# A change to a kernel

A Trainium2 kernel in Tile for eight cores. Each change is traced through the code before it is run; then its result is given, and at the end why.

## The inputs

From the reference program:

~~~python
D_MODEL = 1024
BATCH = 1
SEQ = 256
DEPTH = 2
HEAD_DIM = 64
D_MIX = D_MODEL
NSA_HEADS = (D_MIX // 2) // HEAD_DIM
NSA_KV_HEADS = 2
NSA_GROUP = NSA_HEADS // NSA_KV_HEADS
CMP_LEN = 32
CMP_STRIDE = 16
CMP_HIDDEN = 256
SLC_BLOCK = 64
SLC_TOPK = 16
WINDOW = 512
WIN_BLOCK = 128
SEL_QBLOCK = 64
N_BRANCH = 3
CONV_CH = D_MIX // 4
CONV_K = 31
RET_HEADS = (D_MIX // 4) // HEAD_DIM
RET_CHUNK = 128
ROPE_BASE = 10000.0
D_FF = ((8 * D_MODEL // 3 + 255) // 256) * 256
N_EXPERTS = 8
TOP_K = 2
MOE_BLOCK = 256
NSA_Q_W = NSA_HEADS * HEAD_DIM
NSA_KV_W = NSA_KV_HEADS * HEAD_DIM
NSA_GATE_W = NSA_HEADS * N_BRANCH
RET_W = RET_HEADS * HEAD_DIM
IN_SPLITS = (NSA_Q_W, NSA_KV_W, NSA_KV_W, NSA_KV_W, NSA_KV_W, NSA_KV_W, NSA_KV_W, NSA_GATE_W, 2 * CONV_CH, RET_W, RET_W, RET_W, RET_W)
D_IN = NSA_Q_W + 6 * NSA_KV_W + NSA_GATE_W + 2 * CONV_CH + 4 * RET_W
NEG_INF = -1e30
FORCE_SCORE = 1e9
EPS = 1e-6
kernel_name = 'hybrid_nsa_conformer_retention_moe'
def setup_float32(seed: int = 0) -> dict:
    key = jax.random.key(0)
    ks = jax.random.split(key, 20)
    L = DEPTH
    ND = (DEPTH + 1) // 2
    NM = DEPTH // 2
    nrm = lambda k, shape, s: jax.random.normal(k, shape, jnp.float32) * s
    return {
        'x': nrm(ks[0], (BATCH, SEQ, D_MODEL), 1.0),
        'ln_attn': 1.0 + nrm(ks[1], (L, D_MODEL), 0.1),
        'w_in': nrm(ks[2], (L, D_MODEL, D_IN), D_MODEL ** -0.5),
        'cmp_pe': nrm(ks[3], (L, 2, CMP_LEN, HEAD_DIM), 0.1),
        'cmp_w1': nrm(ks[4], (L, 2, CMP_LEN * HEAD_DIM, CMP_HIDDEN), (CMP_LEN * HEAD_DIM) ** -0.5),
        'cmp_w2': nrm(ks[5], (L, 2, CMP_HIDDEN, HEAD_DIM), CMP_HIDDEN ** -0.5),
        'conv_w': nrm(ks[6], (L, CONV_K, CONV_CH), CONV_K ** -0.5),
        'conv_b': nrm(ks[7], (L, CONV_CH), 0.02),
        'conv_ln_g': 1.0 + nrm(ks[8], (L, CONV_CH), 0.1),
        'conv_ln_b': nrm(ks[9], (L, CONV_CH), 0.02),
        'conv_pw': nrm(ks[10], (L, CONV_CH, CONV_CH), CONV_CH ** -0.5),
        'ret_gn': 1.0 + nrm(ks[11], (L, RET_W), 0.1),
        'w_out': nrm(ks[12], (L, D_MIX, D_MODEL), D_MIX ** -0.5),
        'ln_ffn': 1.0 + nrm(ks[13], (L, D_MODEL), 0.1),
        'ffn_w13': nrm(ks[14], (ND, D_MODEL, 2 * D_FF), D_MODEL ** -0.5),
        'ffn_w2': nrm(ks[15], (ND, D_FF, D_MODEL), D_FF ** -0.5),
        'router': nrm(ks[16], (NM, D_MODEL, N_EXPERTS), D_MODEL ** -0.5),
        'moe_w13': nrm(ks[17], (NM, N_EXPERTS, D_MODEL, 2 * D_FF), D_MODEL ** -0.5),
        'moe_w2': nrm(ks[18], (NM, N_EXPERTS, D_FF, D_MODEL), D_FF ** -0.5),
        'ln_final': 1.0 + nrm(ks[19], (D_MODEL,), 0.1),
    }
def setup_float32(seed=0):
    import zlib
    import numpy as np
    out = dict(_drawn_inputs(seed))
    spreads = {}
    factors = {'conv_ln_b': 3.084}
    for name, (base, spread) in spreads.items():
        noise = np.random.default_rng([zlib.crc32(name.encode()), seed]).standard_normal(out[name].shape)
        drawn = base * np.exp(spread * noise) if base else spread * noise
        out[name] = __import__('jax').numpy.asarray(drawn.astype(out[name].dtype))
    for name, factor in factors.items():
        out[name] = (out[name] * factor).astype(out[name].dtype)
    return out
def setup_inputs():
    return {k: jnp.asarray(v).astype(jnp.bfloat16) for k, v in setup_float32(0).items()}
~~~

## The kernel

This version passes the check below. Parts that the changes do not touch are left out, as marked.

~~~python
import numpy as np
import ml_dtypes
import concourse.bass as bass
from concourse import mybir
BF = mybir.dt.bfloat16
F32 = mybir.dt.float32
F16 = mybir.dt.float16
U32 = mybir.dt.uint32
I32 = mybir.dt.int32
A = mybir.AluOpType
AF = mybir.ActivationFunctionType
X = mybir.AxisListType.X
# ... lines 13 to 22 left out
def _tables():
    bf = ml_dtypes.bfloat16
    i = np.arange(128)
    ident = np.eye(128, dtype=np.float32)
# ... lines 27 to 33 left out
    perm = ident[:, i ^ 32]
    iota = np.broadcast_to(np.arange(256, dtype=np.float32), (128, 256))
    valid = (i >= 31).astype(np.float32)[:, None]
    cb = np.concatenate([ident, causal, cmp.reshape(128, 32), upper, diag4, perm, iota, valid], axis=1).astype(bf)
# ... lines 38 to 41 left out
    rope = np.concatenate([np.tile(co, (4, 1)), np.concatenate([si, -si, si, -si], axis=0)], axis=1).astype(np.float16)
    lg = np.log1p(-np.exp2(-5.0 - np.arange(4, dtype=np.float64)))
    pc = np.zeros((8, 128, 384 + 8), np.float32)
    for c in range(8):
# ... lines 46 to 48 left out
        pc[c, :, 0:128] = d
        pc[c, :, 128:256] = cr
        pc[c, :, 256:384] = d
        pc[c, :, 384 + c] = 1.0
    return cb, rope, pc.astype(np.float16)
def kernel(tc, ins, outs):
# ... lines 55 to 69 left out
    with tc.sbuf_pool(name="const", bufs=1) as cpool, \
# ... lines 71 to 75 left out
        def psum(shape, name):
            return pp.tile(shape, F32, name=name, tag="ps")
# ... lines 78 to 95 left out
        V = Engine(nc.vector)
        S = Engine(nc.scalar)
        T = Engine(nc.tensor)
        mm = T.matmul
        def fresh():
            for e in (V, S, T):
                e.prev = None
        def behind(later, earlier):
            tc.add_manual_dep(later.ins, earlier.ins.name,
                              mybir.DependencyInfo(mybir.DependencyClass.NoSync, mybir.DependencyReason.DATA),
                              reason="order on one engine")
        def act(out, in_, func, **kw):
            return S.activation(out=out, in_=in_, func=func, **kw)
        nc.scalar.preload_act_table_set("natural_log_exp_and_others")
        ones_b = cpool.tile([128, 128], BF, name="ones_b")
        V.memset(ones_b[:], 1.0)
        ones_f = cpool.tile([128, 128], F32, name="ones_f")
        V.memset(ones_f[:], 1.0)
        ones_m = cpool.tile([128, 128], BF, name="ones_m")
        V.memset(ones_m[:], 1.0 / 256)
        epsn = cpool.tile([128, 2], F32, name="epsn")
        V.memset(epsn[:, 0:1], 1e-6)
        V.memset(epsn[:, 1:2], 1e-5)
        wz = cpool.tile([128, 512], F16, name="wz")
        V.memset(wz[:], 0.0)
        scr = cpool.tile([1, 8], F16, name="scr")
        V.memset(scr[:, bass.ds(pid_v, 1)], 0.0)
        xf = opool.tile([128, 2, 1024], BF, name="xf", offset=33344)
        for a in range(2):
            dma(out=xf[:, a, :], in_=ins["x"][0, 128 * a:128 * a + 128, :])
        cb = cpool.tile([128, 833], BF, name="cb")
        dma(out=cb[:], in_=cb_d[:, :])
        xs = cpool.tile([32, 1024], BF, name="xs")
        dma(out=xs[:], in_=ins["x"][0, bass.ds(pid * 32, 32), :])
        rows = cpool.tile([104, 128], BF, name="rows")
        dma(out=rows[0:16, :], in_=ins["ln_attn"].rearrange("l (k p) -> (l k) p", p=128))
        dma(out=rows[40:104, :], in_=ins["cmp_pe"].rearrange("l v (j r) d -> (l v j) (r d)", r=2))
        dma2(out=rows[16:32, :], in_=ins["ln_ffn"].rearrange("l (k p) -> (l k) p", p=128))
        dma2(out=rows[32:40, :], in_=ins["ln_final"].rearrange("(k p) -> k p", p=128))
        crows = cpool.tile([8, 128], BF, name="crows")
        for i, key in enumerate(("conv_ln_g", "conv_ln_b")):
            for l in range(2):
                for m in range(2):
                    j = 4 * i + 2 * l + m
                    dma2(out=crows[j:j + 1, :].rearrange("o (r q) -> o r q", r=8),
                         in_=ins[key][l:l + 1].rearrange("l (r m q) -> l m r q", m=2, q=16)[:, m])
# ... lines 142 to 148 left out
        valid = cb[:, 832:833]
        gates = []
        def after(*inst):
            gates[:] = inst
        def bulk(out, in_):
            i = dma(out=out, in_=in_)
            for g in gates:
                tc.add_manual_dep(i.ins, g.ins.name,
                                  mybir.DependencyInfo(mybir.DependencyClass.Sync, mybir.DependencyReason.DATA),
                                  reason="keep bulk loads out of the exchanges' way")
            return i
        def load_win(l):
            w = opool.tile([128, 8, 739], BF, name=f"win{l}", offset=(17408, 61440)[l])
            s = ins["w_in"][l].rearrange("(k p) n -> p k n", p=128)
            todo = [(512 + kv * 128 + grp * 64, 64, 256),
                    (pid * 64, 64, 0), (768 + grp * 64, 64, 64), (1024 + grp * 64, 64, 128),
                    (1304 + pid * 32, 32, 192), (1560 + pid * 32, 32, 224), (1280 + pid * 3, 3, 736),
                    (1816 + rh * 64, 64, 384), (2072 + rh * 64, 64, 448),
                    (896 + grp * 64, 64, 512), (1152 + grp * 64, 64, 576),
                    (2328 + rh * 64, 64, 640), (2584 + pid * 32, 32, 704)]
            def more(n):
                for c0, m, d0 in todo[:n]:
                    bulk(out=w[:, :, d0:d0 + m], in_=s[:, :, bass.ds(c0, m)])
                del todo[:n]
                return w
            return more
        cmps = {}
        def load_cmp(l, part=(0, 1)):
            if l not in cmps:
                cmps[l] = (opool.tile([128, 16, 128], BF, name=f"cw1_{l}", offset=(29248, 73280)[l]),
                           wpool.tile([128, 64], BF, name=f"cw2_{l}"))
            w, w2 = cmps[l]
            s = ins["cmp_w1"][l, bass.ds(kv, 1)].rearrange("v (j p) h -> p (v j) h", p=128)
            for n in part:
                bulk(out=w[:, 8 * n:8 * n + 8], in_=s[:, 8 * n:8 * n + 8, bass.ds(hid * 128, 128)])
                if n == 1:
                    bulk(out=w2[:], in_=ins["cmp_w2"][l, bass.ds(kv, 1), bass.ds(hid * 128, 128), :].rearrange("v h d -> (v h) d"))
            return w, w2
        posts = {}
        def load_post(l, n):
            if l not in posts:
                posts[l] = (opool.tile([96, 8, 1024], BF, name=f"wo{l}", offset=(45056, 17408)[l]),
                            opool.tile([128, 2, 1024], BF, name=f"wob{l}", offset=(38016, 33792)[l]))
            wo, wob = posts[l]
# ... lines 193 to 199 stand in the diff
        more0(1)
        cmp0 = load_cmp(0)
        more0(8)
        rope = cpool.tile([128, 2, 256], F16, name="rope")
        dma(out=rope[:].rearrange("p a t -> p (a t)"), in_=rp_d[:, :])
        win0 = more0(14)
        pc = cpool.tile([128, 392], F16, name="pc")
        dma(out=pc[:], in_=pc_d[bass.ds(pid, 1), :, :].rearrange("a p n -> (a p) n"))
        onehot = pc[:, 384:392]
        cwr = cpool.tile([64, 32], BF, name="cwr")
        gnb = cpool.tile([128, 2, 32], BF, name="gnb")
        dma2(out=cwr[0:62, :], in_=ins["conv_w"].rearrange("l t c -> (l t) c")[:, bass.ds(pid2 * 32, 32)])
        dma2(out=cwr[62:64, :], in_=ins["conv_b"][:, bass.ds(pid2 * 32, 32)])
        for l in range(2):
            dma2(out=gnb[:, l, :], in_=ins["ret_gn"][l:l + 1, bass.ds(pid2 * 32, 32)].to_broadcast([128, 32]))
        pwr = cpool.tile([128, 2, 2, 256], BF, name="pwr")
        pwn = cpool.tile([128, 2, 2, 256], BF, name="pwn")
        rt = cpool.tile([128, 8, 8], BF, name="rt")
        dma2(out=rt[:], in_=ins["router"][0].rearrange("(k p) e -> p k e", p=128))
        ffn = []
        def load_ffn(n):
            if not ffn:
                fw = opool.tile([128, 8 * 704 + 3 * 1024], BF, name="fw", offset=0)
                ffn[:] = [fw[:, 0:5632].rearrange("p (k n) -> p k n", k=8), fw[:, 5632:8704].rearrange("p (m n) -> p m n", m=3)]
            fw13, fw2 = ffn
            s13 = ins["ffn_w13"][0].rearrange("(k p) n -> p k n", p=128)
            if n < 2:
                bulk(out=fw13[:, :, 352 * n:352 * n + 352], in_=s13[:, :, bass.ds(2816 * n + pid * 352, 352)])
            else:
                bulk(out=fw2[:, 0:2, :], in_=ins["ffn_w2"][0, 0:256, :].rearrange("(m p) n -> p m n", p=128))
                bulk(out=fw2[0:96, 2, :], in_=ins["ffn_w2"][0, 256:352, :])
        ew13 = []
        e13 = ins["moe_w13"][0, 0].rearrange("(k p) n -> p k n", p=128)
        piece = [0]
        def load_ew13(n):
            h, end = piece[0], piece[0] + n
            while h < end:
                j, b, k = h // 8, h // 4 % 2, 2 * (h % 4)
                if h % 8 == 0:
                    ew13.append(wpool.tile([128, 2, 8, 256], BF, name=f"ew13_{j}") if j < 7 else
                                opool.tile([128, 2, 8, 256], BF, name=f"ew13_{j}", offset=45056 + 8192 * (j - 7)))
                m = 2 if h % 2 == 0 and h + 2 <= end else 1
                bulk(out=ew13[j][:, b, k:k + 2 * m], in_=e13[:, k:k + 2 * m, 2816 * b + 256 * j:2816 * b + 256 * j + 256])
                h += m
            piece[0] += n
        e2 = ins["moe_w2"][0, 0].rearrange("(m p) n -> p m n", p=128)
        ew2 = []
        def load_ew2():
            for u in range(4):
                t = opool.tile([128, 22, 256], BF, name=f"ew2_{u}", offset=11264 * u)
                for m in range(0, 22, 8):
                    n = min(8, 22 - m)
                    bulk(out=t[:, m:m + n, :], in_=e2[:, m:m + n, 256 * u:256 * u + 256])
                ew2.append(t)
        ident = cpool.tile([128, 128], F16, name="ident")
        V.tensor_copy(ident[:], ident_b)
# ... lines 256 to 261 left out
        colT = cpool.tile([128, 104], F32, name="colT")
# ... lines 263 to 265 left out
        peT = cpool.tile([128, 2, 16], BF, name="peT")
        V.tensor_copy(peT[:].unsqueeze(2), colT[:, 40:104].rearrange("p (l v j) -> p l v j", l=2, v=2)[:, :, bass.ds(kv_v, 1), :])
        lt = {}
        def conv_consts():
            rt32 = cpool.tile([128, 8, 8], F32, name="rt32")
            nc.gpsimd.tensor_copy(rt32[:], rt[:])
            cwT = cpool.tile([128, 18], F32, name="cwT")
# ... lines 273 to 277 left out
            def rest():
# ... lines 279 to 283 left out
                ccol = cpool.tile([128, 2, 8], F32, name="ccol")
                V.tensor_copy(ccol[:, 0, :], pcc[:])
                V.tensor_scalar(out=ccol[:, 1, :], in0=ccol[:, 0, :], scalar1=-1.0, scalar2=None, op0=A.mult)
                wd = []
                for l in range(2):
                    t = cpool.tile([128, 8, 32], BF, name=f"wd{l}")
                    (V, nc.gpsimd)[l].tensor_tensor(out=t[:], in0=diag4_b.unsqueeze(1).to_broadcast([128, 8, 32]),
                                                    in1=cwT[:, 8 * l:8 * l + 8].unsqueeze(2).to_broadcast([128, 8, 32]), op=A.mult)
# ... lines 292 to 311 left out
        def sync_dep(later, earlier):
            tc.add_manual_dep(later.ins, earlier.ins.name,
# ... lines 314 to 341 left out
        def exchange(src, dst, pattern):
            with tc.collective(replica_groups=G8, shared_outs=[dst], sems=1) as cc:
                inc = cc.remote_dma_broadcast_einops(dst, src, remote_sem=cc.sems[0], rearrange=pattern)
                cc.wait_inc(cc.sems[0], inc, acquire=[dst])
        def alltoall(src, dst):
            with tc.collective(replica_groups=G8, shared_outs=[dst], sems=1) as cc:
                inc = cc.remote_dma_broadcast_einops(dst, src, remote_sem=cc.sems[0], rearrange="R p S f -> S p R f")
                cc.wait_inc(cc.sems[0], inc, acquire=[dst])
        def all_tokens(h, name):
            ha = apool.tile([128, 8, 256], F16, name="ha_" + name, tag="ha")
            gather(h[:].rearrange("p k t -> p (k t)"), ha[:], "R p f -> S p R f")
# ... lines 353 to 357 left out
        def cmp_bias(l, cw1):
# ... lines 359 to 361 left out
            b = cpool.tile([128, 1], F32, name=f"peb{l}")
            V.tensor_copy(b[:], p[:])
            return b
        def mixer(l, xT, hv, hk, win, cmpw, post, peb, w):
# ... lines 366 to 378 left out
            S.copy(out=c2[0:64, 0:128], in_=pk[0][:])
            S.copy(out=c2[64:128, 0:127], in_=pk[0][:, 1:128])
# ... lines 381 to 384 left out
            def compress():
# ... lines 386 to 388 left out
                V.tensor_scalar(out=ch[:], in0=pch[:], scalar1=peb[:, 0:1], scalar2=None, op0=A.add)
            if l == 0:
                peb = cmp_bias(l, cw1)
# ... lines 392 to 400 left out
            if l == 1:
                S.copy(out=qT[:], in_=p1[0:64, :])
                S.copy(out=ksT[:], in_=p1[64:128, :])
                compress()
            act(ce[:], ch[:], AF.Exp, scale=-1.0)
            V.tensor_scalar(out=ce[:], in0=ce[:], scalar1=1.0, scalar2=None, op0=A.add)
            V.reciprocal(out=ce[:], in_=ce[:])
            ch16 = tpool.tile([128, 15], F16, name="ch16")
            V.tensor_tensor(out=ch16[:], in0=ch[:], in1=ce[:], op=A.mult)
            if l == 0:
                consts()
                S.copy(out=qT[:], in_=p1[0:64, :])
                S.copy(out=ksT[:], in_=p1[64:128, :])
            p2 = psum([128, 256], "p_2")
            proj(128, p2[:], 128)
            S.copy(out=kwT[:], in_=p2[0:64, :])
            ec = tpool.tile([32, 256], F32, name="ec")
            act(ec[:], p2[96:128, :], AF.Exp, scale=-1.0)
            act(ec[:], ec[:], AF.Ln, bias=ones_f[0:32, 0:1])
            act(ec[:], ec[:], AF.Exp, scale=-1.0)
            def keys():
                pck = psum([64, 80], "p_ck")
                mm(pck[:, 0:15], lhsT=cw2[:], rhs=ch16[:], start=True, stop=True)
                mm(pck[0:15, 16:80], lhsT=ch16[:], rhs=cw2[:], start=True, stop=True)
                cks = apool.tile([64, 80], F32, name=f"cks{l}", tag="cks")
                nc.gpsimd.memset(cks[:], 0.0)
                V.tensor_copy(cks[:, 0:15], pck[:, 0:15])
                cks_i = V.tensor_copy(cks[0:15, 16:80], pck[0:15, 16:80])
                ckr = apool.tile([64, 8, 80], F32, name=f"ckr{l}", tag="ckr")
                gather(cks[:], ckr[:], "R p f -> S p R f")
                w["cks"](cks_i)
                return ckr
            if l == 0:
                ckr = keys()
            p3 = psum([128, 256], "p_3")
# ... lines 436 to 447 stand in the diff
                mm(pB[:, 256 * b + 128:256 * b + 256], lhsT=ident_b, rhs=causal_b, start=False, stop=True)
            mx = tpool.tile([128, 2, 3], F32, name="mx")
            nmx = tpool.tile([128, 2, 3], F32, name="nmx")
            pr = tpool.tile([128, 800], F16, name="pr")
            sm = tpool.tile([128, 2, 3], F32, name="sm")
            def exps(segs):
                for src, c0, n, a, b in segs:
                    act(pr[:, c0:c0 + n], src, AF.Exp, scale=0.125, bias=nmx[:, a, b:b + 1], accum_out=sm[:, a, b:b + 1])
            V.reduce_max(out=mx[:, 0, 1:3], in_=pA[:].rearrange("p (b n) -> p b n", b=2), axis=X)
            V.tensor_scalar(out=nmx[:, 0, 1:3], in0=mx[:, 0, 1:3], scalar1=-0.125, scalar2=None, op0=A.mult)
# ... lines 458 to 460 left out
            V.tensor_tensor(out=hg[:], in0=p2[64:96, :], in1=ec[:], op=A.mult)
            for q in range(4):
                V.tensor_copy(hc[32 * q:32 * q + 32, 30 - q:286 - q], hg[:])
            V.reduce_max(out=mx[:, 1, 1:3], in_=pB[:].rearrange("p (b n) -> p b n", b=2), axis=X)
            V.tensor_scalar(out=nmx[:, 1, 1:3], in0=mx[:, 1, 1:3], scalar1=-0.125, scalar2=None, op0=A.mult)
            exps([(pA[:, 0:128], 0, 128, 0, 1), (pA[:, 128:256], 128, 128, 0, 2)])
            prr = psum([64, 2, 256], "p_rr")
            for i in range(2):
                mm(prr[:, i, :], lhsT=ident[:, 64 * i:64 * i + 64], rhs=rr[:, 0, :], start=True, stop=False)
                mm(prr[:, i, :], lhsT=perm_b[:, 64 * i:64 * i + 64], rhs=rr[:, 1, :], start=False, stop=True)
            rqk = apool.tile([64, 2, 256], F16, name=f"rqk{l}", tag="rqk")
# ... lines 472 to 482 stand in the diff
            cx = tpool.tile([32, 256], F16, name="cx")
            act(cx[:], pcv[:], AF.Identity, bias=lt["cwT"][0:32, 16 + l:17 + l])
            wt = tpool.tile([128, 2, 3], F32, name="wt")
            dg = tpool.tile([128, 2, 3, 128], F16, name="dg")
            def diag(a, b):
                V.tensor_scalar(out=dg[:, a, b, :], in0=ident[:], scalar1=wt[:, a, b:b + 1], scalar2=None, op0=A.mult)
            V.reciprocal(out=wt[:, :, 1:3], in_=sm[:, :, 1:3])
            mine = ckr[:, bass.ds(grp_v * 4, 4), :]
            kcT = tpool.tile([64, 15], F16, name="kcT")
            vc = tpool.tile([15, 64], F16, name="vc")
# ... lines 493 to 579 stand in the diff
            for b in range(2):
                mm(po[:, 128:256], lhsT=vv[:, 1, 64 * b:64 * b + 64], rhs=pt[:, b, 256:384], start=False, stop=False)
            mm(po[:], lhsT=vc[:], rhs=ptc[:], start=False, stop=True)
            of = apool.tile([96, 256], F16, name=f"of{l}", tag="of")
            of_i = S.copy(out=of[0:64, :], in_=po[:])
# ... lines 585 to 594 stand in the diff
            exchange(of[:].rearrange("p (s t) -> p s t", s=8), fr[:], "R p S f -> S p R f")
            w["of"](of_i, of2_i)
            if l == 0:
                pw_rest = pw_consts()
            warm(of_i, 2 if l == 0 else 3)
            z = tpool.tile([128, 3, 2, 32], F32, name="z")
            V.tensor_tensor(out=z[:, 0], in0=cd[:], in1=ls[:, 1:2, :].to_broadcast([128, 2, 32]), op=A.mult)
            ccol = lt["ccol"]
            for m in range(2):
                jg, jb = 2 * l + m, 4 + 2 * l + m
                act(z[:, 1, m, :], z[:, 0, m, :], AF.Exp, scale=ccol[:, 1, jg:jg + 1], bias=ccol[:, 1, jb:jb + 1])
                V.tensor_scalar(out=z[:, 2, m, :], in0=z[:, 0, m, :], scalar1=ccol[:, 0, jg:jg + 1],
                                scalar2=ccol[:, 0, jb:jb + 1], op0=A.mult, op1=A.add)
            if l == 0:
                pw_rest()
            V.tensor_scalar(out=z[:, 1], in0=z[:, 1], scalar1=1.0, scalar2=None, op0=A.add)
            V.reciprocal(out=z[:, 1], in_=z[:, 1])
            u16 = tpool.tile([128, 2, 32], F16, name="u16")
            V.tensor_tensor(out=u16[:], in0=z[:, 2], in1=z[:, 1], op=A.mult)
            wo, wob = post()
            py = psum([128, 8, 32], "p_y")
            def heads(ns):
# ... lines 617 to 630 stand in the diff
            xn = apool.tile([128, 8, 32], F32, name=f"xm{l}", tag="xB")
            V.tensor_tensor(out=xn[:], in0=xT[:], in1=py[:], op=A.add)
            placed[0] = False
            return xn
        def reduce_back(xT, srcs, yrs, parts, name, tag, landed=lambda: None, dve=None, ready=lambda: None):
            with tc.collective(replica_groups=G8, shared_outs=[t[:] for t in yrs], sems=2) as cc:
                ready()
                inc = [cc.remote_dma_broadcast_einops(t[:], s, remote_sem=sem, rearrange="R p S f -> S p R f")
# ... lines 639 to 643 left out
            for (a, b), yr in zip(parts, yrs):
                if dve:
                    placed[0] = True
                    t = tpool.tile([128, 7, 128], F16, name="ysum", tag="ls")
                    V.tensor_tensor(out=t[:, 0:4], in0=yr[:, 0:4, :], in1=yr[:, 4:8, :], op=A.add)
                    V.tensor_tensor(out=t[:, 4:6], in0=t[:, 0:2], in1=t[:, 2:4], op=A.add)
                    xv = xn[:, a:b, :].rearrange("p k t -> p (k t)")
                    V.tensor_tensor(out=t[:, 6], in0=t[:, 4], in1=t[:, 5], op=A.add)
                    V.tensor_tensor(out=xv, in0=xT[:, a:b, :].rearrange("p k t -> p (k t)"), in1=t[:, 6], op=A.add)
# ... lines 653 to 656 left out
                for r in range(8):
                    mm(p[:], lhsT=ident[:], rhs=yr[:, r, :], start=(r == 0), stop=(r == 7))
                V.tensor_tensor(out=xn[:, a:b, :].rearrange("p k t -> p (k t)"),
                                in0=xT[:, a:b, :].rearrange("p k t -> p (k t)"), in1=p[:], op=A.add)
            return xn
        def swiglu(pab, out, n):
            s = tpool.tile([128, 256], F32, name="sil", bufs=2)
            act(s[0:n, 0:pab.shape[2]], pab[:, 0, :], AF.Silu)
            return V.tensor_tensor(out=out, in0=s[0:n, 0:pab.shape[2]], in1=pab[:, 1, :], op=A.mult)
        warm(first, 3)
        ss = cpool.tile([128, 4], F32, name="ss")
        jk = apool.tile([128, 2, 1024], BF, name="jk", tag="ysrc")
        act(jk[:, 0, :], xf[:, 0, :], AF.Square, accum_out=ss[:, 0:1])
        V.scalar_tensor_tensor(out=jk[:, 1, :], in0=xf[:, 1, :], scalar=1.0, in1=xf[:, 1, :], op0=A.mult, op1=A.mult,
# ... lines 671 to 673 left out
        V.tensor_scalar(out=xr[:, 0, :], in0=xf[:, 0, :], scalar1=ss[:, 2:3], scalar2=None, op0=A.mult)
        act(xr[:, 1, :], xf[:, 1, :], AF.Copy, scale=ss[:, 3:4])
        hk = apool.tile([128, 8, 256], F16, name="hk_0", tag="hk")
        for k2 in range(4):
            p = psum([128, 2, 256], "p_t0")
            for u in range(2):
                for a in range(2):
                    k = 2 * k2 + u
                    mm(p[:, u, 128 * a:128 * a + 128], lhsT=xr[:, a, 128 * k:128 * k + 128], rhs=ident[:], start=True, stop=True)
            for u in range(2):
                k = 2 * k2 + u
                if u == 0:
                    act(hk[:, k, :], p[:, u, :], AF.Copy, scale=colT[:, k:k + 1])
                else:
                    V.tensor_scalar(out=hk[:, k, :], in0=p[:, u, :], scalar1=colT[:, k:k + 1], scalar2=None, op0=A.mult)
        ld = {}
# ... lines 690 to 693 left out
        def load_some(n):
            def go(*i):
                after(*i)
                load_ew13(n)
            return go
        def cks0(i):
# ... lines 700 to 729 stand in the diff
            p = psum([128, 2, 256], "p_f")
            for b in range(2):
                for k in range(8):
                    m_ = mm(v3(p[0:n, b, :]), lhsT=fw13[:, k, 352 * b + 128 * i:352 * b + 128 * i + n], rhs=kview(ha, k),
                            start=(k == 0), stop=(k == 7))
            m_ = swiglu(p[0:n], fa[0:n, i, :], n)
        ysrc = apool.tile([128, 2, 8, 4, 32], F16, name="ysrc0", tag="ysrc")
        for n2 in range(4):
# ... lines 738 to 740 left out
                for i, kk in ((0, 128), (1, 128), (2, 96)):
                    last = mm(p[:, u, :], lhsT=fw2[0:kk, i, 128 * n:128 * n + 128], rhs=fa[0:kk, i, :], start=(i == 0), stop=(i == 2))
            eng = S.copy if n2 % 2 == 0 else V.tensor_copy
            y_i = eng(out=ysrc[:, n2 // 2, :, 2 * (n2 % 2):2 * (n2 % 2) + 2, :].rearrange("p s u t -> p u s t"),
                      in_=p[:].rearrange("p u (s t) -> p u s t", s=8))
# ... lines 746 to 752 stand in the diff
        xT = reduce_back(xT, [ysrc[:, u].rearrange("p s n t -> p s (n t)") for u in range(2)], yrs, ((0, 4), (4, 8)), "xr_0", "xA")
        h = norm(xT, colT[:, 8:16], "a1")
        ha = all_tokens(h, "a1")
        hk1 = apool.tile([128, 8, 256], F16, name="hk_1", tag="hk")
        for k in range(8):
# ... lines 758 to 769 stand in the diff
        gcol = colT[:, 24:32].unsqueeze(2).to_broadcast([128, 8, 32])
        placed[0] = True
        act(sq[:], xT[:], AF.Square)
        V.tensor_tensor(out=xg[:], in0=xT[:], in1=gcol, op=A.mult)
        V.tensor_copy(h[:], xg[:])
# ... lines 775 to 786 left out
        for u in range(2):
            p = psum([48, 512], "p_tr")
            for a, n in ((0, 32), (1, 16)):
                for k in range(4):
                    i = mm(p[32 * a:32 * a + n, 128 * k:128 * k + 128], lhsT=h[:, 4 * u + k, 16 * a:16 * a + n], rhs=ident[:], start=True, stop=True)
            ptr.append(p)
# ... lines 793 to 800 left out
        V.tensor_scalar(out=lg[:], in0=plg[:], scalar1=rf1[:, 1:2], scalar2=None, op0=A.mult)
        V.max(out=m1[:], in_=lg[:])
        V.tensor_tensor(out=gt[:, 0:1], in0=m1[:, 1:2], in1=m1[:, 0:1], op=A.subtract)
        act(gt[:, 1:2], gt[:, 0:1], AF.Exp)
        V.max_index(out=i1[:], in_max=m1[:], in_values=lg[:])
        V.tensor_scalar(out=gt[:, 2:3], in0=gt[:, 1:2], scalar1=1.0, scalar2=None, op0=A.add)
        V.tensor_copy(f1[:], i1[:, 0:2])
        V.reciprocal(out=gt[:, 2:3], in_=gt[:, 2:3])
        V.tensor_tensor(out=gt[:, 3:4], in0=gt[:, 1:2], in1=gt[:, 2:3], op=A.mult)
        for j in range(2):
            V.tensor_scalar(out=oh[:, j, :], in0=iota[0:48, 0:8], scalar1=f1[:, j:j + 1], scalar2=gt[:, 2 + j:3 + j],
                            op0=A.is_equal, op1=A.mult)
        for a in range(2):
            gs_i = V.tensor_tensor(out=gs[:, a, :], in0=oh[32 * a:32 * a + 16, 0, :], in1=oh[32 * a:32 * a + 16, 1, :], op=A.add)
        for u in range(2):
            h_i = act(hs[:, 512 * u:512 * u + 512], ptr[u][:], AF.Copy, scale=rf1[:, 1:2])
# ... lines 817 to 820 left out
        with tc.collective(replica_groups=G8, shared_outs=[hx[:], gx[:]], sems=3) as cc:
            sent = [(hx[:, 0, :], hs[0:16, :]), (gx[:].rearrange("q a d -> q (a d)"), gs[:].rearrange("q a d -> q (a d)")),
                    (hx[:, 1, :], hs[32:48, :])]
            inc = [cc.remote_dma_broadcast_einops(o, s, remote_sem=sem, repeat="R q f -> S (R q) f")
# ... lines 825 to 827 left out
        ms = apool.tile([128, 2], BF, name="ms")
        ge = apool.tile([128, 2], F32, name="ge")
        mine = gx[:, :, bass.ds(pid_v, 1)].rearrange("p a o -> p (a o)")
        V.tensor_scalar(out=ms[:], in0=mine, scalar1=0.0, scalar2=None, op0=A.is_gt)
        after(gs_i)
        load_ew13(88 - piece[0])
# ... lines 834 to 844 left out
        def pick(base, n, tag):
# ... lines 846 to 849 left out
            for a in range(2):
                V.tensor_scalar(out=sel[:, a, :], in0=iota[:, base:base + n], scalar1=pos[:, a:a + 1], scalar2=ms32[:, a:a + 1],
                                op0=A.is_equal, op1=A.mult)
            for a in range(2):
                V.tensor_scalar(out=selg[:, a, :], in0=iota[:, base:base + n], scalar1=pos[:, a:a + 1], scalar2=ge[:, a:a + 1],
                                op0=A.is_equal, op1=A.mult)
# ... lines 856 to 934 left out
        yeb = [tpool.tile([N1, n, 128], F16, name=f"ye_{n}", tag=t) for n, t in ((6, "pr"), (2, "rr"))]
# ... lines 936 to 938 left out
        for n in range(0, 8, 2):
            def mid(m):
                for u in range(2 if n else 0):
                    if m == 0:
                        yes.append(turned(n - 2 + u, yTs[u]))
                    elif m == 8:
                        scatter(n - 2 + u)
# ... lines 946 to 999 left out
        with tc.collective(replica_groups=G8, shared_outs=[oas[0][:], oas[1][:]], sems=2) as cc:
            inc = [cc.remote_dma_broadcast_einops(oas[u][:], oss[u][:], remote_sem=cc.sems[u], repeat="R p f -> S p R f")
# ... lines 1002 to 1006 left out
~~~

## The check

Each version is built for the chip and then run in the instruction-level simulator with its race detector on. The run must end, and the outputs must be finite and agree with the reference within bounds. A version can fail by a data race, a semaphore race, a deadlock, NaN or inf, wrong values, a read of memory that it has not written, or a refusal by the build. The simulator fills memory that was never written with NaN and refuses most reads of bytes that still belong to an earlier tile. Tile gives a tile its slot at its first write; tiles of one tag take their slots in the order in which the code first writes them, while other ready work may be reordered; a deadlock over slots is found when the kernel is built.

## Change 1, to the kernel above

~~~diff
--- before.py
+++ after.py
@@ -193,7 +193,9 @@
             if n == 0:
                 bulk(out=wob[:], in_=ins["w_out"][l, 512:768, :].rearrange("(m p) n -> p m n", p=128))
             elif n == 1:
-                bulk(out=wo[0:64], in_=ins["w_out"][l, 0:512, :].rearrange("(r p) n -> p r n", p=64))
+                bulk(out=wo[0:64, 0:4], in_=ins["w_out"][l, 0:256, :].rearrange("(r p) n -> p r n", p=64))
+            elif n == 2:
+                bulk(out=wo[0:64, 4:8], in_=ins["w_out"][l, 256:512, :].rearrange("(r p) n -> p r n", p=64))
             else:
                 bulk(out=wo[64:96], in_=ins["w_out"][l, 768:1024, :].rearrange("(r p) n -> p r n", p=32))
         more0 = load_win(0)
@@ -436,12 +438,12 @@
             proj(384, p3[:], 128)
             rr = tpool.tile([128, 2, 256], F16, name="rr")
             V.tensor_tensor(out=rr[:], in0=p3[:].unsqueeze(1).to_broadcast([128, 2, 256]), in1=rope[:], op=A.mult)
+            if l == 1:
+                ckr = keys()
             pA = psum([128, 256], "p_A")
             for b, kT in ((0, ksT), (1, kwT)):
                 mm(pA[:, 128 * b:128 * b + 128], lhsT=ident_b, rhs=causal_b, start=True, stop=False)
                 mm(pA[:, 128 * b:128 * b + 128], lhsT=qT[:, 0:128], rhs=kT[:, 0:128], start=False, stop=True)
-            if l == 1:
-                ckr = keys()
             pB = psum([128, 512], "p_B")
             for b, kT in ((0, ksT), (1, kwT)):
                 mm(pB[:, 256 * b:256 * b + 256], lhsT=qT[:, 128:256], rhs=kT[:], start=True, stop=False)
@@ -472,11 +474,18 @@
             S.copy(out=rqk[:], in_=prr[:])
             exps([(pB[:, 0:256], 256, 256, 1, 1), (pB[:, 256:512], 512, 256, 1, 2)])
             p4 = psum([128, 2, 227], "p_4")
-            def proj4(a):
+            def proj4(a, mid=lambda: None):
                 for k in range(8):
+                    if k == 6:
+                        mid()
                     i = mm(p4[:, a, :], lhsT=hk(k, a), rhs=win[:, k, 512:739], start=(k == 0), stop=(k == 7))
                 return i
             proj4(0)
+            prs = psum([128, 384], "p_rs")
+            mm(prs[:, 0:256], lhsT=rqk[:, 1, 0:128], rhs=rqk[:, 0, :], start=True, stop=True)
+            mm(prs[:, 256:384], lhsT=rqk[:, 1, 128:256], rhs=rqk[:, 0, 128:256], start=True, stop=True)
+            rpt = tpool.tile([128, 384], F16, name="rpt")
+            V.tensor_tensor(out=rpt[:], in0=prs[:], in1=pc[:, 0:384], op=A.mult)
             pcv = psum([32, 256], "p_cv")
             for i in range(8):
                 cv_i = mm(pcv[:], lhsT=lt["wd"][l][:, i, :], rhs=hc[:, 4 * i:4 * i + 256], start=(i == 0), stop=(i == 7))
@@ -493,87 +502,79 @@
             V.tensor_tensor(out=kcT[:], in0=mine[:, 0, 0:15], in1=mine[:, 1, 0:15], op=A.add)
             V.tensor_tensor(out=vc[:], in0=mine[0:15, 2, 16:80], in1=mine[0:15, 3, 16:80], op=A.add)
             w["cv"](cv_i)
-            proj4(1)
+            pc2 = []
+            def taps():
+                pc2.append(psum([16, 2, 256], "p_c2"))
+                for m in range(2):
+                    mm(pc2[0][:, m, :], lhsT=ident[0:32, 16 * m:16 * m + 16], rhs=cx[:], start=True, stop=True)
+            proj4(1, taps)
+            csr = apool.tile([16, 8, 2, 32], F16, name=f"csr{l}", tag="csr")
+            csr_i = S.copy(out=csr[:].rearrange("q s m t -> q m s t"), in_=pc2[0][:].rearrange("q m (s t) -> q m s t", s=8))
+            cvr = apool.tile([128, 64], F16, name=f"cvr{l}", tag="cvr")
+            exchange(csr[:].rearrange("q s m t -> q s (m t)"), cvr[:], "R q S f -> S (R q) f")
+            w["csr"](csr_i)
             pC = psum([128, 2, 16], "p_C")
             for a in range(2):
                 mm(pC[:, a, 0:15], lhsT=ident_b, rhs=cmpm_b[:, 16 * a:16 * a + 15], start=True, stop=False)
                 mm(pC[:, a, 0:15], lhsT=qT[:, 128 * a:128 * a + 128], rhs=kcT[:], start=False, stop=True)
-            prs = psum([128, 384], "p_rs")
-            mm(prs[:, 0:256], lhsT=rqk[:, 1, 0:128], rhs=rqk[:, 0, :], start=True, stop=True)
-            mm(prs[:, 256:384], lhsT=rqk[:, 1, 128:256], rhs=rqk[:, 0, 128:256], start=True, stop=True)
-            pc2 = psum([16, 2, 256], "p_c2")
-            for m in range(2):
-                mm(pc2[:, m, :], lhsT=ident[0:32, 16 * m:16 * m + 16], rhs=cx[:], start=True, stop=True)
-            vv = apool.tile([128, 2, 192], F16, name=f"vv{l}", tag="vv")
-            S.copy(out=vv[:], in_=p4[:, :, 0:192])
             eg = tpool.tile([128, 2, 35], F32, name="eg")
             act(eg[:], p4[:, :, 192:227], AF.Exp, scale=-1.0)
-            csr = apool.tile([16, 8, 2, 32], F16, name=f"csr{l}", tag="csr")
-            csr_i = S.copy(out=csr[:].rearrange("q s m t -> q m s t"), in_=pc2[:].rearrange("q m (s t) -> q m s t", s=8))
-            cvr = apool.tile([128, 64], F16, name=f"cvr{l}", tag="cvr")
-            exchange(csr[:].rearrange("q s m t -> q s (m t)"), cvr[:], "R q S f -> S (R q) f")
-            w["csr"](csr_i)
-            V.reduce_max(out=mx[:, :, 0], in_=pC[:, :, 0:15], axis=X)
-            V.tensor_scalar(out=nmx[:, :, 0], in0=mx[:, :, 0], scalar1=-0.125, scalar2=None, op0=A.mult)
-            exps([(pC[:, 0, 0:15], 768, 15, 0, 0), (pC[:, 1, 0:15], 784, 15, 1, 0)])
-            V.tensor_scalar(out=eg[:], in0=eg[:], scalar1=1.0, scalar2=None, op0=A.add)
-            V.reciprocal(out=eg[:], in_=eg[:])
-            V.tensor_tensor(out=wt[:, :, 1:3], in0=wt[:, :, 1:3], in1=eg[:, :, 33:35], op=A.mult)
-            for a in range(2):
-                diag(a, 1)
-                act(dg[:, a, 2, :], ident[:], AF.Copy, scale=wt[:, a, 2:3])
-            rpt = tpool.tile([128, 384], F16, name="rpt")
-            V.tensor_tensor(out=rpt[:], in0=prs[:], in1=pc[:, 0:384], op=A.mult)
-            sg = tpool.tile([128, 2, 32], F32, name="sg")
-            V.tensor_tensor(out=sg[:], in0=eg[:, :, 0:32], in1=p4[:, :, 192:224], op=A.mult)
+            sgp = tpool.tile([128, 2, 32], F32, name="sgp")
+            nc.gpsimd.tensor_scalar(out=sgp[:], in0=eg[:, :, 0:32], scalar1=1.0, scalar2=-1.0, op0=A.add, op1=A.pow)
+            nc.gpsimd.tensor_tensor(out=sgp[:], in0=sgp[:], in1=gnb[:, l, :].unsqueeze(1).to_broadcast([128, 2, 32]), op=A.mult)
+            vv = apool.tile([128, 2, 192], F16, name=f"vv{l}", tag="vv")
+            V.tensor_copy(vv[:], p4[:, :, 0:192])
             pro = psum([128, 2, 64], "p_ro")
             mm(pro[:, 0, :], lhsT=rpt[:, 0:128], rhs=vv[:, 0, 128:192], start=True, stop=True)
             mm(pro[:, 1, :], lhsT=rpt[:, 128:256], rhs=vv[:, 0, 128:192], start=True, stop=False)
             mm(pro[:, 1, :], lhsT=rpt[:, 256:384], rhs=vv[:, 1, 128:192], start=False, stop=True)
-            V.tensor_tensor(out=eg[:, 0, 32:33], in0=eg[:, 0, 32:33], in1=valid, op=A.mult)
-            V.reciprocal(out=wt[:, :, 0], in_=sm[:, :, 0])
-            V.tensor_tensor(out=wt[:, :, 0], in0=wt[:, :, 0], in1=eg[:, :, 32], op=A.mult)
-            for a in range(2):
-                diag(a, 0)
+            V.reduce_max(out=mx[:, :, 0], in_=pC[:, :, 0:15], axis=X)
+            V.tensor_scalar(out=nmx[:, :, 0], in0=mx[:, :, 0], scalar1=-0.125, scalar2=None, op0=A.mult)
+            exps([(pC[:, 0, 0:15], 768, 15, 0, 0), (pC[:, 1, 0:15], 784, 15, 1, 0)])
+            eb = eg[:, :, 32:35]
+            V.tensor_scalar(out=eb, in0=eb, scalar1=1.0, scalar2=None, op0=A.add)
+            V.reciprocal(out=eb, in_=eb)
+            V.tensor_tensor(out=wt[:, :, 1:3], in0=wt[:, :, 1:3], in1=eg[:, :, 33:35], op=A.mult)
+            pt = apool.tile([128, 2, 384], F16, name=f"pt{l}", tag="pt")
+            pT = []
+            for b in range(2):
+                diag(0, b + 1)
+                diag(1, b + 1)
+                t = psum([128, 384], "p_T")
+                mm(t[:, 0:128], lhsT=pr[:, 128 * b:128 * b + 128], rhs=dg[:, 0, b + 1, :], start=True, stop=True)
+                mm(t[:, 128:256], lhsT=pr[:, 256 + 256 * b:384 + 256 * b], rhs=dg[:, 1, b + 1, :], start=True, stop=True)
+                t_i = mm(t[:, 256:384], lhsT=pr[:, 384 + 256 * b:512 + 256 * b], rhs=dg[:, 1, b + 1, :], start=True, stop=True)
+                pT.append(t)
+            w["T"](t_i)
             st = tpool.tile([128, 2, 6], F32, name="st")
             mv = tpool.tile([128, 2, 2], F32, name="mv")
             for a in range(2):
                 V.bn_stats(out=st[:, a, :], in_=pro[:, a, :])
             for a in range(2):
                 V.bn_aggr(out=mv[:, a, :], in_=st[:, a, :])
-            V.tensor_tensor(out=sg[:], in0=sg[:], in1=gnb[:, l, :].unsqueeze(1).to_broadcast([128, 2, 32]), op=A.mult)
-            pt = apool.tile([128, 2, 384], F16, name=f"pt{l}", tag="pt")
-            pT = []
-            for b in range(2):
-                t = psum([128, 384], "p_T")
-                mm(t[:, 0:128], lhsT=pr[:, 128 * b:128 * b + 128], rhs=dg[:, 0, b + 1, :], start=True, stop=True)
-                mm(t[:, 128:256], lhsT=pr[:, 256 + 256 * b:384 + 256 * b], rhs=dg[:, 1, b + 1, :], start=True, stop=True)
-                t_i = mm(t[:, 256:384], lhsT=pr[:, 384 + 256 * b:512 + 256 * b], rhs=dg[:, 1, b + 1, :], start=True, stop=True)
-                pT.append(t)
-            w["T"](t_i)
+            V.tensor_tensor(out=eg[:, 0, 32:33], in0=eg[:, 0, 32:33], in1=valid, op=A.mult)
+            V.reciprocal(out=wt[:, :, 0], in_=sm[:, :, 0])
+            V.tensor_tensor(out=wt[:, :, 0], in0=wt[:, :, 0], in1=eg[:, :, 32], op=A.mult)
+            for a in range(2):
+                diag(a, 0)
+            pmu = psum([128, 32], "p_mu")
             pTc = psum([15, 256], "p_Tc")
             for a in range(2):
                 mm(pTc[:, 128 * a:128 * a + 128], lhsT=pr[:, 768 + 16 * a:783 + 16 * a], rhs=dg[:, a, 0, :], start=True, stop=True)
-            pmu = psum([128, 32], "p_mu")
-            for m in range(2):
-                mm(pmu[:], lhsT=ones_m[:], rhs=cvr[:, 32 * m:32 * m + 32], start=(m == 0), stop=(m == 1))
             S.copy(out=pt[:, 0, :], in_=pT[0][:])
             S.copy(out=pt[:, 1, :], in_=pT[1][:])
             rs = tpool.tile([128, 2, 2], F32, name="rs")
             rstd_of(rs[:, 1, :], mv[:, :, 1], 1.0, epsn[:, 1:2], rs[:, 0, :])
             ptc = tpool.tile([15, 256], F16, name="ptc")
             S.copy(out=ptc[:], in_=pTc[:])
+            sg = tpool.tile([128, 2, 32], F32, name="sg")
+            V.tensor_tensor(out=sg[:], in0=p4[:, :, 192:224], in1=sgp[:], op=A.mult)
             ro = tpool.tile([128, 2, 32], F32, name="ro")
             ro16 = tpool.tile([128, 2, 32], F16, name="ro16")
             for a in range(2):
                 V.tensor_scalar(out=ro[:, a, :], in0=pro[:, a, bass.ds(par_v * 32, 32)], scalar1=mv[:, a, 0:1], scalar2=rs[:, 1, a:a + 1],
                                 op0=A.subtract, op1=A.mult)
             V.tensor_tensor(out=ro16[:], in0=ro[:], in1=sg[:], op=A.mult)
-            cd = tpool.tile([128, 2, 32], F32, name="cd")
-            V.tensor_tensor(out=cd[:], in0=cvr[:].rearrange("p (m t) -> p m t", m=2),
-                            in1=pmu[:].unsqueeze(1).to_broadcast([128, 2, 32]), op=A.subtract)
-            cq = tpool.tile([128, 2, 32], BF, name="cq")
-            act(cq[:], cd[:], AF.Square)
             po = psum([64, 256], "p_o")
             for b in range(2):
                 mm(po[:], lhsT=vv[:, 0, 64 * b:64 * b + 64], rhs=pt[:, b, 0:256], start=(b == 0), stop=False)
@@ -585,10 +586,17 @@
             prt = psum([32, 256], "p_rt")
             for a in range(2):
                 mm(prt[:, 128 * a:128 * a + 128], lhsT=ro16[:, a, :], rhs=ident[:], start=True, stop=True)
+            of2_i = V.tensor_copy(of[64:96, :], prt[:])
+            for m in range(2):
+                mm(pmu[:], lhsT=ones_m[:], rhs=cvr[:, 32 * m:32 * m + 32], start=(m == 0), stop=(m == 1))
+            cd = tpool.tile([128, 2, 32], F32, name="cd")
+            V.tensor_tensor(out=cd[:], in0=cvr[:].rearrange("p (m t) -> p m t", m=2),
+                            in1=pmu[:].unsqueeze(1).to_broadcast([128, 2, 32]), op=A.subtract)
+            cq = tpool.tile([128, 2, 32], BF, name="cq")
+            act(cq[:], cd[:], AF.Square)
             pva = psum([128, 32], "p_va")
             for m in range(2):
                 mm(pva[:], lhsT=ones_m[:], rhs=cq[:, m, :], start=(m == 0), stop=(m == 1))
-            of2_i = V.tensor_copy(of[64:96, :], prt[:])
             ls = tpool.tile([128, 2, 32], F32, name="lns")
             rstd_of(ls[:, 1, :], pva[:], 1.0, epsn[:, 1:2], ls[:, 0, :])
             fr = apool.tile([96, 8, 32], F16, name=f"fr{l}", tag="fr")
@@ -617,14 +625,14 @@
                 for n in ns:
                     for r in range(8):
                         mm(py[:, n, :], lhsT=wo[:, r, 128 * n:128 * n + 128], rhs=fr[:, r, :], start=(n + r == 0), stop=False)
-            heads(range(3))
+            heads(range(7))
             ppw = psum([128, 2, 32], "p_pw")
             for j in range(2):
                 for m in range(2):
                     mm(ppw[:, j, :], lhsT=pwr[:, l, m, 128 * j:128 * j + 128], rhs=u16[:, m, :], start=(m == 0), stop=(m == 1))
             t16 = tpool.tile([128, 2, 32], F16, name="t16")
             V.tensor_copy(t16[:], ppw[:])
-            heads(range(3, 8))
+            heads(range(7, 8))
             for n in range(8):
                 for j in range(2):
                     mm(py[:, n, :], lhsT=wob[:, j, 128 * n:128 * n + 128], rhs=t16[:, j, :], start=False, stop=(n + j == 8))
@@ -700,30 +708,27 @@
             after(i)
             load_post(0, 0)
             bulk(out=pwn[:], in_=ins["conv_pw"].rearrange("l (j p) n -> p l j n", p=128))
-            load_ffn(0)
+            load_post(0, 1)
         def cv0(i):
             after(i)
-            load_post(0, 2)
+            load_post(0, 3)
         def csr0(i):
             after(i)
-            load_post(0, 1)
-        def t0(i):
-            after(i)
-            load_cmp(1, (0,))
+            load_post(0, 2)
         def of0(*i):
             after(*i)
-            load_ffn(1)
-            load_ffn(2)
-            load_cmp(1, (1,))
+            for n in range(3):
+                load_ffn(n)
         def hv0(out, k, a=None):
             return (out, hk[:, k, :]) if a is None else (out, hk[:, k, 128 * a:128 * a + 128])
         xT = mixer(0, xT, hv0, lambda k, a: hk[:, k, 128 * a:128 * a + 128], win0, cmp0, lambda: posts[0], None,
-                   {"cks": cks0, "cv": cv0, "csr": csr0, "T": t0, "of": of0})
+                   {"cks": cks0, "cv": cv0, "csr": csr0, "T": lambda i: None, "of": of0})
         fw13, fw2 = ffn
         h = norm(xT, colT[:, 16:24], "f0")
         after(hl[0])
-        win1 = load_win(1)(13)
-        load_ew13(4)
+        load_cmp(1, (0, 1))
+        more1 = load_win(1)
+        more1(10)
         ha = all_tokens(h, "f0")
         fa = apool.tile([128, 3, 256], F16, name="fa")
         for i, n in ((0, 128), (1, 128), (2, 96)):
@@ -746,7 +751,8 @@
             if n2 == 2:
                 tables("natural_log_exp_and_others", y_i)
         after(y_i)
-        load_ew13(9)
+        win1 = more1(3)
+        load_ew13(4)
         ld["peb"] = cmp_bias(1, cmps[1][0])
         warm(last, 4)
         yrs = [apool.tile([128, 8, 128], F16, name=f"yr_0{u}", tag=("hk", "ckr")[u]) for u in range(2)]
@@ -758,12 +764,11 @@
             eng = (nc.gpsimd, V)[k % 2]
             eng.tensor_copy(v3(hk1[:, k, :]), kview(ha, k))
         after(hl[0])
-        load_post(1, 0)
-        load_post(1, 1)
-        load_post(1, 2)
+        for n in range(4):
+            load_post(1, n)
         load_ew13(3)
         xT = mixer(1, xT, hv1, lambda k, a: hk1[:, k, 128 * a:128 * a + 128], win1, cmps[1], lambda: posts[1],
-                   ld["peb"], {"cks": load_some(7), "cv": load_some(6), "csr": load_some(5), "T": load_some(6), "of": load_some(20)})
+                   ld["peb"], {"cks": load_some(7), "cv": load_some(6), "csr": load_some(5), "T": load_some(2), "of": load_some(20)})
         sq = tpool.tile([128, 8, 32], BF, name="sq")
         xg = tpool.tile([128, 8, 32], F32, name="xg")
         h = apool.tile([128, 8, 32], F16, name="h_f1", tag="h")
~~~

### Trace

1. The diff, in order.
- `load_post`: `wo[0:64]` is split into `0:4` (n=1) and `4:8` (n=2); rows 64:96 move to the `else`, n=3.
- Layer 1's `keys()` moves ahead of `pA`; PSUM tag "ps".
- `proj4` gains `mid`, called at k=6. `prs`/`rpt` move to just after `proj4(0)`.
- `taps` writes `pc2` inside `proj4(1)`. `csr` and its exchange come earlier, and `pC` comes after them.
- `sgp` is new, on GpSimd. `vv` goes from S to V. `eg` is finished only in columns 32:35. `pro`, the `pT` loop, `diag` and `sg` change order.
- `pmu` is declared early but written after `prt`; `cd`, `cq`, `pva` follow it.
- `heads` is split 7/1 instead of 3/5.
- Weight loads move: `load_ffn`, `load_cmp(1)`, `load_win(1)`, `load_post`, and the `load_ew13` counts.

2. Are all `wo` bytes written? n=1 takes w_out rows 0:256 as r=0..3, p=64. n=2 takes rows 256:512 as r=4..7. n=3 takes rows 768:1024 as r=0..7, p=32, into partitions 64:96. n=0 takes rows 512:768 into `wob`. Layer 0 calls 0 and 1 in `cks0`, 3 in `cv0`, 2 in `csr0`; layer 1 runs `range(4)`. Each of the four pieces is loaded once per layer, before `heads` reads `wo`.

3. `load_win(1)`: `todo` holds 13 entries. `more1(10)` issues ten and deletes them; `win1 = more1(3)` issues the last three and returns the same `w`. `load_cmp(1, (0, 1))` writes both halves of cw1 and `w2`. `cmp_bias(1, cmps[1][0])` comes later in the code, so the writes precede the reads.

4. Do the overlays by offset still hold? `fw` is 8704*2 = 17408 bytes at 0..17408. `win0` starts at 17408 and ends at 29232. `wo0` is 45056..61440, `win1` 61440..73264, `cw1_1` 73280..77376. None of the delayed loads overlaps another tile of that phase. `fw13, fw2 = ffn` follows mixer 0, in which `of0` runs all of `load_ffn(0..2)`, so `ffn` is filled.

5. `load_ew13`: the totals are 4, 7, then +7=14, +6=20, +5=25, +2=27, +20=47, then `88 - piece[0]` = 41 reaching 88. An append needs h to land on every multiple of 8. From 4: h=4 (m=2), 6 (m=1, since 8>7). From 7: m=1, h=8 appends. 14, 16 (append), 18; 20, 22, 24 (append, m=1); 25 and 26 with m=1; 27 with m=1, 28, 30, 32 and so on; 46 with m=1; 47 with m=1; 48 appends; the pairs go on to 86. A pair begins at even h, so k is 0 or 4 and k+4 stays within 8. Eleven tiles result, every piece loaded once. j=7, the first to overlay `wo0`, now begins later (h=56, after the mixer), and j=9 on `win1` likewise.

6. `taps` in the middle of an open group: `p4` is 2*227*4 = 1816 bytes, one bank. At k=6 of a=1 the group is open; `pc2` is another tile, and live tiles never share a bank. The Trainium skill's PSUM page says that `first_mm` clears only the bank holding its output. So the `start=True` of `pc2` leaves p4's bits alone, and k=6,7 accumulate. The `start=True` at a=1, k=0 clears bits in p4's bank, but a=0 is complete by then and its data stays.

7. Can `taps` deadlock? It needs `cx`, a ScalarE read of `pcv`, whose matmuls come before `proj4(1)`. ScalarE work ahead of `cx` (`exps` on pA/pB, the `rqk` copy) depends on earlier matmuls and on earlier VectorE work (`nmx`, `rr`), none of which needs `proj4(1)`. There is no wait on k=6 or 7, so no cycle.

8. PSUM slots, by first write: p_2, (p_ck), p_3, p_A, p_B, p_rr, p_4, p_rs, p_cv, p_c2, p_C, p_ro, p_T, p_T, p_Tc, p_o, p_rt, p_mu, p_va. For layer 1, p_ck falls between p_3 and p_A. `pmu` is declared before `pTc` but takes no slot until after `prt`. The pool's `bufs` is left out. Suppose eight: p_4 to the second p_T fill eight, and `pTc` takes a released slot, such as p_rs's after `rpt`. Does p_4 block anyone? Its last reader is `sg`, on V, needing only `sgp` and p4. Even if `pTc` had to wait for p_4, `sg` depends on no `pTc` result: `ptc` is read off by ScalarE, after the `rstd_of` on `mv`. For `po`, `prt`, `pmu`, `pva` the earlier readers `cx`, `csr`, `exps` on pC and `ro` all precede or are independent of them. No slot cycle is visible.

9. Layer 1's `keys()` earlier: `pck` needs `ch16` and `cw2`, both made above `p2`. `ckr` is read at `mine`, below. The exchange order remains cks, csr, of on every core.

10. `rpt` needs `prs`, which needs `rqk`, copied before `proj4(0)`; `pc` is loaded at the start. `pro` reads `rpt` and `vv`, both written above it. `pro[:, 1]` begins with `start=True` after slice 0 is done and adds once with `start=False`; correct.

11. `vv` on VectorE reads p4 while ScalarE's `eg` exp reads the same bank. The PSUM page warns that even two reads by different engines in one bank and quadrant collide. Does anything order them? Both go through Tile, which serializes a same-bank pair of two engines within one tensor. Closed.

12. `sgp`: GpSimd reads `eg[:, :, 0:32]`, an SBUF tile, so the rule against PSUM is respected; `gnb` is SBUF as well, and p4 is multiplied later by V. The value is (1+e^-x)^-1 * gn, and `sg` multiplies by x: the same product as before. V changes only `eg[:, :, 32:35]`, disjoint from GpSimd's columns. The second GpSimd instruction reads what the first wrote, partition by partition on the same core, and is tracked as a dependency. Is `A.pow` legal as op1 on GpSimd? The Trainium skill does not say; no printed line uses it. This stays a small open risk of a refusal. The tile adds 2*32*4 = 256 bytes; growth is small.

13. Order of the gates: `wt[:, :, 1:3]` is the reciprocal of `sm`, then is multiplied by `eg[:, :, 33:35]` after `eb` is inverted, then `diag(0,b+1)` and `diag(1,b+1)` write each `dg` block that the three matmuls of that b read. For b=0 these are dg[:,0,1] and dg[:,1,1]; for b=1, index 2. Index 0 follows `sm[:, :, 0]`, which `exps` on pC wrote, and the valid mask on column 32. `pTc` reads pr 768:783 and 784:799, both written.

14. `pmu` to `cd` to `cq` to `pva` to `ls` keeps its chain, and `cvr` is acquired by the earlier exchange. The waits that go with `csr` moved with the block: `exchange` is used whole. `of2_i` is assigned before `w["of"](of_i, of2_i)`.

15. `heads(range(7))` then `range(7, 8)`: only n=0, r=0 carries `start=True`. `ppw` is in another bank. n=7 is written first by r=0 with clear bits, so it overwrites, then adds. The `wob` loop follows with stop at n+j==8, that is n=7, j=1. Same sum.

16. Weighing: no counted load, group, slot or gate goes wrong. The riskiest new access is `taps` amid the open p4 group, closed by the separate `pc2` bank; next is GpSimd's `sgp` beside V's update of `eg`, closed by the disjoint `eb = eg[:, :, 32:35]`. What remains is `pow` on GpSimd, a possible refusal and not a shown one. The forecast is a pass.

Verdict before the run: it passes the check (chance of passing: 83 in 100).

### Result

The version was refused by the build.

~~~text
AssertionError: tensor_scalar on nc.gpsimd: op0=add and op1=pow must each be one of bypass, add, subtract, mult, max, min, is_equal, is_gt, is_ge, is_le, is_lt, the Pool engine's TENSOR_SCALAR op set (neuron-cc: NCC_IXCG966 "Instruction engine check failed (Pool)"; a bit-vector op pair is a Vector-engine-only form there, NCC_IBIR766). not_equal and the bit-vector ops run on nc.vector.tensor_scalar; divide, pow, mod and abs_max on neither engine's tensor_scalar
~~~

## Trying a fix

Step 12 left this open. The message's op0=add and op1=pow are the `sgp` line's `A.add, A.pow`; pow stands for the power -1, and neither engine's tensor_scalar takes it. The repair must supply that inverse: `V.reciprocal`, beside `eb`'s, between GpSimd's add and multiply. No other printed line uses pow.

~~~diff
--- before.py
+++ after.py
@@ -521,6 +521,5 @@
             act(eg[:], p4[:, :, 192:227], AF.Exp, scale=-1.0)
             sgp = tpool.tile([128, 2, 32], F32, name="sgp")
-            nc.gpsimd.tensor_scalar(out=sgp[:], in0=eg[:, :, 0:32], scalar1=1.0, scalar2=-1.0, op0=A.add, op1=A.pow)
-            nc.gpsimd.tensor_tensor(out=sgp[:], in0=sgp[:], in1=gnb[:, l, :].unsqueeze(1).to_broadcast([128, 2, 32]), op=A.mult)
+            nc.gpsimd.tensor_scalar(out=sgp[:], in0=eg[:, :, 0:32], scalar1=1.0, scalar2=None, op0=A.add)
             vv = apool.tile([128, 2, 192], F16, name=f"vv{l}", tag="vv")
             V.tensor_copy(vv[:], p4[:, :, 0:192])
@@ -535,4 +534,6 @@
             V.tensor_scalar(out=eb, in0=eb, scalar1=1.0, scalar2=None, op0=A.add)
             V.reciprocal(out=eb, in_=eb)
+            V.reciprocal(out=sgp[:], in_=sgp[:])
+            nc.gpsimd.tensor_tensor(out=sgp[:], in0=sgp[:], in1=gnb[:, l, :].unsqueeze(1).to_broadcast([128, 2, 32]), op=A.mult)
             V.tensor_tensor(out=wt[:, :, 1:3], in0=wt[:, :, 1:3], in1=eg[:, :, 33:35], op=A.mult)
             pt = apool.tile([128, 2, 384], F16, name=f"pt{l}", tag="pt")
~~~

GpSimd keeps an add and a multiply, both in the permitted set, and VectorE inverts the same 64 values per partition. `sg` still comes after the multiply, and Tile orders the three accesses to `sgp`. No tile or byte is added. The refusal came during the build, so a slot deadlock or a lack of space may still hide behind it; the PSUM order traced in step 8 makes that unlikely. Chance of passing: 82 in 100.

The patched version passed the check.

The run confirms that the build takes GpSimd's add with `scalar2=None` and that outputs stay in bounds; the patched version was not run on a chip. The patch cures the fault. It gives up forming `sgp` on GpSimd alone: one reciprocal returns to VectorE, between two GpSimd instructions. Its placing beside `eb`'s was not tested apart. The set in the message is that of `tensor_scalar`; the multiply is a `tensor_tensor`, which the message does not speak of and the build of the patched version took. Counting the read by `sg`, four instructions access `sgp`. The forecast leans on step 8, which only supposed eight slots.

## Why change 1 failed

The deciding rule comes from the message: `tensor_scalar` on GpSimd takes only ops from the Pool engine's set, for `op0` and `op1` alike, and the builder asserts this while it makes the instruction. Moving the line unchanged to VectorE would not have helped. Before the change the sigmoid was formed on VectorE by an add and `V.reciprocal`, so no power was asked of either engine.

On a chip. The build refuses this version, so no program exists and nothing reaches a chip.

The trace in hindsight. Step 12 reached the very place, asked "Is `A.pow` legal as op1 on GpSimd?", and left it as "a small open risk". Step 16 then ranked `taps` in the open p4 group first and `sgp` beside `eg` next, and kept `pow` as a remainder; that weighing was the false step. The replaced lines gave the hint: they formed the same sigmoid with a `V.tensor_scalar` add and `V.reciprocal`, and the other printed `tensor_scalar` calls use only mult, add, subtract, is_equal and is_gt. The only new op in the change deserved most of the weight.

Step 5's count holds: a pair starts only at an even h, so `2 * (h % 4)` gives 0 or 4 there and the slice ends by 8.

To carry over. When a change moves arithmetic to GpSimd `tensor_scalar`, check each of op0 and op1 against the Pool op set in the message; `pow` is not in it, and VectorE's `tensor_scalar` does not take it either.
